# A change to a kernel

A Trainium2 kernel in Tile. Each change is traced through the code before it is run; then its result is given, and at the end why.

## The inputs

From the reference program:

~~~python
D_MODEL = 2048
BATCH = 1
SEQ = 256
DEPTH = 1
CHUNK = 64
N_MEM = 256
RET_WIDTH = D_MODEL // 2
RET_HEADS = 8
RET_HEAD_DIM = RET_WIDTH // RET_HEADS
LRU_WIDTH = D_MODEL - RET_WIDTH
LRU_BLOCKS = 8
LRU_BLOCK_DIM = LRU_WIDTH // LRU_BLOCKS
CONV_WIDTH = 4
LRU_C = 8.0
IN_COLS = 4 * RET_WIDTH + 2 * LRU_WIDTH
XATTN_HEADS = 4
XATTN_HEAD_DIM = D_MODEL // XATTN_HEADS
PEER_HEADS = 8
PEER_N_KEYS = 128
PEER_N_EXPERTS = PEER_N_KEYS * PEER_N_KEYS
PEER_QUERY_DIM = 256
PEER_HALF = PEER_QUERY_DIM // 2
PEER_TOPK = 16
PEER_BLOCK = 128
ROPE_BASE = 10000.0
NORM_EPS = 1e-6
GN_EPS = 1e-5
kernel_name = 'hybrid_retention_rglru_peer_layer'
_drawn_inputs = setup_inputs
def setup_inputs(seed: int = 0) -> dict:
    key = jax.random.key(seed)
    ks = jax.random.split(key, 32)
    f32 = jnp.float32
    L = DEPTH
    def nrm(k, shape, scale):
        return scale * jax.random.normal(k, shape, f32)
    def gain(k, shape):
        return 1.0 + 0.02 * jax.random.normal(k, shape, f32)
    lru_a = jax.random.uniform(ks[10], (L, LRU_WIDTH), f32, 0.9, 0.999)
    return {
        'x': jax.random.normal(ks[0], (BATCH, SEQ, D_MODEL), f32),
        'mem': jax.random.normal(ks[1], (BATCH, N_MEM, D_MODEL), f32),
        'mix_norm_g': gain(ks[2], (L, D_MODEL)),
        'w_in': nrm(ks[3], (L, D_MODEL, IN_COLS), D_MODEL ** -0.5),
        'ret_gn_g': gain(ks[4], (L, RET_WIDTH)),
        'conv_w': nrm(ks[5], (L, CONV_WIDTH, LRU_WIDTH), CONV_WIDTH ** -0.5),
        'conv_b': nrm(ks[6], (L, LRU_WIDTH), 0.01),
        'w_rg': nrm(ks[7], (L, LRU_BLOCKS, LRU_BLOCK_DIM, LRU_BLOCK_DIM), LRU_BLOCK_DIM ** -0.5),
        'b_rg': nrm(ks[8], (L, LRU_BLOCKS, LRU_BLOCK_DIM), 0.01),
        'w_ig': nrm(ks[9], (L, LRU_BLOCKS, LRU_BLOCK_DIM, LRU_BLOCK_DIM), LRU_BLOCK_DIM ** -0.5),
        'b_ig': nrm(ks[11], (L, LRU_BLOCKS, LRU_BLOCK_DIM), 0.01),
        'lru_lambda': jnp.log(lru_a) - jnp.log1p(-lru_a),
        'lru_norm_g': gain(ks[12], (L, LRU_WIDTH)),
        'w_out': nrm(ks[13], (L, D_MODEL, D_MODEL), D_MODEL ** -0.5),
        'xattn_norm_g': gain(ks[14], (L, D_MODEL)),
        'mem_norm_g': gain(ks[15], (L, D_MODEL)),
        'w_xq': nrm(ks[16], (L, D_MODEL, D_MODEL), D_MODEL ** -0.5),
        'w_xk': nrm(ks[17], (L, D_MODEL, D_MODEL), D_MODEL ** -0.5),
        'w_xv': nrm(ks[18], (L, D_MODEL, D_MODEL), D_MODEL ** -0.5),
        'w_xo': nrm(ks[19], (L, D_MODEL, D_MODEL), D_MODEL ** -0.5),
        'ffn_norm_g': gain(ks[20], (L, D_MODEL)),
        'peer_w_q': nrm(ks[21], (L, D_MODEL, PEER_HEADS * PEER_QUERY_DIM), D_MODEL ** -0.5),
        'peer_sub_keys': nrm(ks[22], (L, PEER_HEADS, 2, PEER_N_KEYS, PEER_HALF), PEER_HALF ** -0.5),
        'peer_u': nrm(ks[23], (L, PEER_N_EXPERTS, D_MODEL), D_MODEL ** -0.5),
        'peer_v': nrm(ks[24], (L, PEER_N_EXPERTS, D_MODEL), 0.25),
        'final_norm_g': gain(ks[25], (D_MODEL,)),
    }
def setup_inputs(seed=0):
    import zlib
    import numpy as np
    out = dict(_drawn_inputs(seed))
    spreads = {}
    factors = {'ret_gn_g': 5.348,
     'b_rg': 8.0,
     'b_ig': 8.0,
     'lru_norm_g': 3.709,
     'xattn_norm_g': 8.0,
     'mem_norm_g': 8.0,
     'ffn_norm_g': 30.352,
     'final_norm_g': 7.402}
    for name, (base, spread) in spreads.items():
        noise = np.random.default_rng([zlib.crc32(name.encode()), seed]).standard_normal(out[name].shape)
        drawn = base * np.exp(spread * noise) if base else spread * noise
        out[name] = __import__('jax').numpy.asarray(drawn.astype(out[name].dtype))
    for name, factor in factors.items():
        out[name] = (out[name] * factor).astype(out[name].dtype)
    return out
~~~

## The kernel

This version passes the check below. Parts that the changes do not touch are left out, as marked.

~~~python
from contextlib import ExitStack
import numpy as np
import concourse.bass as bass
import concourse.tile as tile
from concourse import mybir
from concourse._compat import with_exitstack
F32 = mybir.dt.float32
F32R = mybir.dt.float32r
I32 = mybir.dt.int32
U32 = mybir.dt.uint32
AF = mybir.ActivationFunctionType
ALU = mybir.AluOpType
AX = mybir.AxisListType
P = 128
D = 2048
KB = D // P
T = 256
TT = T // P
HD = 8
XH = 4
NQ = 4
QC = 32
EPS = 1e-6
GN_EPS = 1e-5
S_MIX, S_MEM, S_XAT, S_FFN = 0, 16, 32, 48
S_GN, S_CONV, S_CB, S_BR, S_BI, S_LAM, S_LG = 64, 72, 104, 112, 120, 128, 136
S_COLS = 144
RA, RB, RC = 1.1, 2.5, 1.2
ND = 3
RL, RT = 1.55, 2.2
HOLD = (26, 32, 38, 44)
HH_AT = 13
END = 4
WARM = 18
RD = 94
RS = P - RD
NS = RS * P
NCH = (RD + 7) // 8
RG = 8 * NCH
BASE = 38
NSEL = 48
OVK = NSEL - BASE
LEAD = 6
CUT = 4
EARLY = 3
ROW, LOW, TOP = 0x1FFF, 0xFFFFF, 0x3FF00000
AHEAD = 3
ENGINES = None
class Weave:
    def __init__(self):
        self.sides = []
        self.credit = 0.0
        self.rate = 1.0
    def add(self, gen):
        self.sides.append(gen)
    def pump(self, n=1.0):
        self.credit = min(self.credit + n, 3.0)
        while self.credit > 0 and self.sides:
            try:
                self.credit -= next(self.sides[0]) or 0.5
            except StopIteration:
                self.sides.pop(0)
    def drain(self):
        while self.sides:
            self.credit = 1.0
            self.pump(1)
        self.credit = 0.0
@with_exitstack
def hybrid_layer_kernel(ctx: ExitStack, tc: tile.TileContext, a: dict, out: bass.AP, dbg=None):
    nc = tc.nc
    V, A, G, PE = nc.vector, nc.scalar, nc.gpsimd, nc.tensor
    cp = ctx.enter_context(tc.tile_pool(name="cp", bufs=1))
    ws = ctx.enter_context(tc.tile_pool(name="ws", bufs=1))
    b8 = ctx.enter_context(tc.tile_pool(name="b8", bufs=2))
    rp = ctx.enter_context(tc.tile_pool(name="rp", bufs=1))
    ps = ctx.enter_context(tc.tile_pool(name="ps", bufs=2, space=bass.MemoryType.PSUM))
    dp = ctx.enter_context(tc.tile_pool(name="dp", bufs=1, space=bass.MemoryType.DRAM))
    psx = tc.tile_pool(name="psx", bufs=2, space=bass.MemoryType.PSUM)
    banks = [ps, ps, psx.__enter__(), psx]
    banks[3] = banks[2]
    ps2 = tc.tile_pool(name="ps2", bufs=4, space=bass.MemoryType.PSUM)
    ps2_ = ps2.__enter__()
    wv = Weave()
    wv.rate = RA
    def big(name):
        return b32.tile([P, KB, 2 * T], F32R, tag="big", name=name)
    def bigx(name):
        return b8.tile([P, KB, 2 * T], F32R, tag="X", name=name, bufs=1)
    def slot(tag, shape, name, dt=F32):
        return b8.tile(shape, dt, tag=tag, name=name, bufs=3 if tag == "ms" else 2)
    def mm(name):
        banks.append(banks.pop(0))
        return banks[-1].tile([P, 512], F32, tag="mm", name=name)
    def sm(name):
        return ps2_.tile([P, 512], F32, tag="sm", name=name)
    ident = cp.tile([P, P], F32, name="ident")
    iota = cp.tile([P, P], F32, name="iota")
    ones = cp.tile([P, P], F32, name="ones")
    def raw_tile(src):
        t = ws.tile([P, 1024], F32, tag="raw", name="raw", bufs=4)
        nc.sync.dma_start(t, src)
        return t
    def split(raw, hi=None, lo=None):
        if hi is None:
            hi = ws.tile([P, 1024], F32R, tag="hi", name="hi", bufs=4)
            lo = ws.tile([P, 1024], F32R, tag="lo", name="lo", bufs=3)
        A.copy(hi, raw)
        V.tensor_tensor(lo, raw, hi.bitcast(F32), op=ALU.subtract)
        return hi, lo
    def w_mms(j, hi, lo, xt, pt):
        highs = [(0, 8 * j + k) for k in range(8)]
        lows = [(1, 8 * j + k) for k in range(8)]
        for part, kb in highs + lows if j == 0 else highs[:7] + lows + highs[7:]:
            ks = slice((kb - 8 * j) * P, (kb - 8 * j + 1) * P)
            if part == 0:
                PE.matmul(pt, hi[:, ks], xt[:, kb, :], start=(kb == 0), stop=(kb == KB - 1))
            else:
                PE.matmul(pt[:, :T], lo[:, ks], xt[:, kb, :T], start=False, stop=False)
    def whalf(j, src, xt, pt, raw=None):
        hi, lo = split(raw_tile(src) if raw is None else raw)
        w_mms(j, hi, lo, xt, pt)
        wv.pump(wv.rate)
    def wblock(srcs, xt, pt):
        for j, src in enumerate(srcs):
            whalf(j, src, xt, pt)
    def wpair(w, xt, dsts, mid):
        pts = [mm("wp0"), mm("wp1")]
        for i in range(2):
            whalf(0, w[i, 0], xt, pts[i])
        mid()
        for i in range(2):
            whalf(1, w[i, 1], xt, pts[i])
            fold(pts[i], dsts[i])
    def fold(pt, dst):
        t = tp.tile([P, T], F32, tag="t1", name="fold", bufs=5)
        A.copy(t, pt[:, T:])
        V.tensor_tensor(dst, pt[:, :T], t, op=ALU.add)
    def xchunk(srcs, xt, order=range(8), hooks={}):
        p0, p1 = mm("xc0"), mm("xc1")
        n = 0
        for q in order:
# ... lines 142 to 156 left out
            n += 1
            wv.pump(wv.rate)
        return p0, p1
    def rsqrt(dst, ss, n, scale, eps):
        tag = dict(tag="t1", bufs=5) if n == T else dict(tag=f"rq{n}", bufs=2)
        ms = tp.tile([P, n], F32, name="rq_m", **tag)
        V.tensor_scalar(ms, ss, scale, eps, op0=ALU.mult, op1=ALU.add)
        s = tp.tile([P, n], F32, name="rq_s", **tag)
        A.activation(s, ms, AF.Sqrt)
        V.reciprocal(dst, s)
        V.tensor_tensor(s, dst, dst, op=ALU.mult)
        V.tensor_tensor(s, s, ms, op=ALU.mult)
        V.tensor_scalar(s, s, -0.5, 1.5, op0=ALU.mult, op1=ALU.add)
        V.tensor_tensor(dst, dst, s, op=ALU.mult)
    def held_tile(name, after):
        t = slot("ms", [P, D], name)
        V.tensor_copy(t[:, :1], after[:, :1])
        return t
    def rms_rows(src, r, name, after):
        ss4 = cp.tile([P, TT, 2], F32, name=f"{name}_ss4")
# ... lines 177 to 183 left out
        ss = cp.tile([P, TT], F32, name=f"{name}_ss")
# ... lines 185 to 187 left out
    def bcast_row(r, dst):
        dg = tp.tile([P, TT, P], F32, tag="t1", name="diag", bufs=5)
        for tt in range(TT):
            V.tensor_scalar(dg[:, tt], ident, r[:, tt:tt + 1], None, op0=ALU.mult)
        yield 1.0
        pt = sm("bc")
        PE.matmul(pt[:, :T], ones, dg.rearrange("p a b -> p (a b)"), start=True, stop=True)
        V.tensor_copy(dst, pt[:, :T])
        yield 0.3
    def split_x(dst, kb0, src4):
        A.copy(dst[:, kb0:kb0 + 4, :T], src4)
        V.tensor_tensor(dst[:, kb0:kb0 + 4, T:], src4, dst[:, kb0:kb0 + 4, :T].bitcast(F32),
                        op=ALU.subtract)
    def split_gx(dst, kb0, src4, c0):
        for k in range(src4.shape[1]):
            kb = kb0 + k
            g = small[:, c0 + kb:c0 + kb + 1]
            A.activation(dst[:, kb, :T], src4[:, k], AF.Copy, scale=g)
            V.scalar_tensor_tensor(dst[:, kb, T:], src4[:, k], g, dst[:, kb, :T].bitcast(F32),
                                   op0=ALU.mult, op1=ALU.subtract)
    pw = tc.tile_pool(name="pw", bufs=2)
    b32 = pw.__enter__()
    pa = tc.tile_pool(name="pa", bufs=1)
    tp = pa.__enter__()
    small = tp.tile([P, S_COLS], F32, name="small")
# ... lines 213 to 215 left out
    def col_block(w, i, xt, dst):
        pt = mm("wb")
        wblock([w[i, 0], w[i, 1]], xt, pt)
        fold(pt, dst)
# ... lines 220 to 222 left out
    rx = cp.tile([P, TT], F32, name="rx")
    rxb = tp.tile([P, T], F32, tag="rowb", name="rxb")
    def prep_x():
        yield from rms_rows(a["x"], rx, "rx", (xb[:, 0], xb[:, 1]))
        yield from bcast_row(rx, rxb)
    p01 = [mm("w0"), mm("w1")]
    warm0 = tp.tile([P, 16], F32, name="warm0")
# ... lines 230 to 234 left out
    r4 = [ws.tile([P, 1024], F32, tag="raw", name="raw", bufs=4) for _ in range(4)]
    h4 = [ws.tile([P, 1024], F32R, tag="hi", name="hi", bufs=4) for _ in range(4)]
    l4 = {}
    def take_x(n, k0, k1):
        nc.sync.dma_start(x4[n][:, k0:k1], a["xT"][n].rearrange("p (k t) -> p k t", t=T)[:, k0:k1])
    def take_w(n, hf):
        s = slice(512 * hf, 512 * hf + 512)
        nc.sync.dma_start(r4[n][:, s], a["w_xyg"][n % 2, n // 2][:, s])
# ... lines 243 to 250 left out
    def first_high(n, hf):
        s = slice(512 * hf, 512 * hf + 512)
        A.copy(h4[n][:, s], r4[n][:, s])
    def first_low(n, hf):
        if n not in l4:
            l4[n] = ws.tile([P, 1024], F32R, tag="lo", name="lo", bufs=3)
        s = slice(512 * hf, 512 * hf + 512)
        V.tensor_tensor(l4[n][:, s], r4[n][:, s], h4[n][:, s].bitcast(F32), op=ALU.subtract)
    def first_mms(part, kb):
        j, k = divmod(kb, 8)
        ks = slice(k * P, (k + 1) * P)
        for i in range(2):
            if part == 0:
                PE.matmul(p01[i], h4[2 * j + i][:, ks], xT[:, kb, :], start=(kb == 0), stop=(kb == KB - 1))
            else:
                PE.matmul(p01[i][:, :T], l4[2 * j + i][:, ks], xT[:, kb, :T], start=False, stop=False)
# ... lines 267 to 290 left out
    def lru():
        wv.rate = RL
        lam = tp.tile([P, 8], F32, name="lam")
        m = tp.tile([P, 8], F32, name="lam_m")
        e = tp.tile([P, 8], F32, name="lam_e")
        w = tp.tile([P, 8], F32, name="lam_w")
        x = tp.tile([P, 8], F32, tag="t1", name="lam_x", bufs=5)
        nc.sync.dma_start(x, a["small"][:, S_LAM:S_LAM + 8])
        V.tensor_scalar(m, x, -1.0, None, op0=ALU.mult)
        V.tensor_tensor(e, m, x, op=ALU.min)
        A.activation(e, e, AF.Exp)
        V.tensor_scalar(w, e, 1.0, None, op0=ALU.add)
        yield 0.8
        l = tp.tile([P, 8], F32, name="lam_l")
        z = tp.tile([P, 8], F32, name="lam_z")
# ... lines 306 to 312 left out
        V.tensor_tensor(w, w, e, op=ALU.mult)
        V.tensor_scalar(m, x, 0.0, None, op0=ALU.min)
        V.tensor_tensor(lam, m, w, op=ALU.subtract)
        V.tensor_scalar(lam, lam, -4.0, None, op0=ALU.mult)
        yield 1.5
        lt = b32.tile([P, 4, 8, T], F32, tag="big", name="lt")
# ... lines 319 to 322 left out
        for g in range(9):
            if g < 8:
# ... lines 325 to 331 left out
                wr[g] = tp.tile([P, 2, P], F32, tag="t1", name="wri", bufs=5)
# ... lines 333 to 389 left out
    def lru_fin(g):
        split_x(cat["t"], 8 + g, lru_out[0][:, g:g + 4])
        wv.credit -= 1.2
    rm = cp.tile([P, TT], F32, name="rm")
    mem = {}
    def prep_mem():
        yield from rms_rows(a["mem"], rm, "rm", (yb[:, 0], yb[:, 0]))
        rmb = tp.tile([P, T], F32, tag="t1", name="rmb", bufs=5)
# ... lines 398 to 427 left out
    def retention():
        cs = tp.tile([P, TT, 2, 64], F32, tag="t1", name="cs", bufs=5)
        nc.sync.dma_start(cs, a["cs"])
        for t in (qt, kt):
            for tt in range(TT):
# ... lines 433 to 435 left out
                m1 = tp.tile([P, 8, 64], F32, tag="t2", name="ro1", bufs=4)
                m2 = tp.tile([P, 8, 64], F32, tag="t2", name="ro2", bufs=4)
                m3 = tp.tile([P, 8, 64], F32, tag="t2", name="ro3", bufs=4)
# ... lines 439 to 448 left out
        st = tp.tile([P, TT, HD, 6], F32, name="gn_st")
        mv = tp.tile([P, TT, HD, 2], F32, name="gn_mv")
        for h in range(HD):
            hs = slice(h * P, (h + 1) * P)
            md = tp.tile([P, 384], F32, tag="md", name="md")
            nc.sync.dma_start(md, a["md"][h])
            pt = sm("qkT")
            for i, t in enumerate((qt, kt)):
                for tt in range(TT):
                    PE.transpose(pt[:, i * T + tt * P:i * T + (tt + 1) * P], t[:, tt, hs], ident)
            qk = tp.tile([P, 2, T], F32, tag="t2", name="qk", bufs=4)
            A.copy(qk, pt.rearrange("p (a b) -> p a b", a=2))
            yield 0.4
            pc = sm("ret_s")
            PE.matmul(pc[:, :T], qk[:, 1, :P], qk[:, 0, :], start=True, stop=True)
            PE.matmul(pc[:, T:T + P], qk[:, 1, P:], qk[:, 0, P:], start=True, stop=True)
            sT = tp.tile([P, 384], F32, tag="t2", name="sT", bufs=4)
            V.tensor_tensor(sT, pc[:, :384], md, op=ALU.mult)
            yield 0.6
            po = sm("ret_o")
            PE.matmul(po[:, :P], sT[:, :P], vt[:, 0, hs], start=True, stop=True)
            PE.matmul(po[:, P:T], sT[:, P:T], vt[:, 0, hs], start=True, stop=False)
            PE.matmul(po[:, P:T], sT[:, T:], vt[:, 1, hs], start=False, stop=True)
            A.copy(qt[:, :, hs], po[:, :T].rearrange("p (a b) -> p a b", a=2))
            yield 0.3
            for tt in range(TT):
                V.bn_stats(st[:, tt, h], qt[:, tt, hs])
                V.bn_aggr(mv[:, tt, h], st[:, tt, h])
        yield 0.5
        vr = tp.tile([P, TT * HD], F32, name="gn_v")
        V.tensor_copy(vr, mv.rearrange("p a h c -> p (a h) c")[:, :, 1])
        rs = tp.tile([P, TT * HD], F32, name="gn_r")
        rsqrt(rs, vr, TT * HD, 1.0, GN_EPS)
        yield 1.0
        while "gT" not in done:
            yield 3.0
        sg = kt.rearrange("p a (b c) -> p (a b) c", c=T)
        for g in range(0, 8, 4):
            A.activation(sg[:, g:g + 4], gT[:, g:g + 4], AF.Sigmoid)
            yield 1.0
            V.tensor_tensor(gT[:, g:g + 4], gT[:, g:g + 4], sg[:, g:g + 4], op=ALU.mult)
            yield 1.0
        ct = cat["t"]
        zt = None
        for h in range(HD):
            hs = slice(h * P, (h + 1) * P)
            for tt in range(TT):
                V.tensor_scalar(qt[:, tt, hs], qt[:, tt, hs], mv[:, tt, h, 0:1],
                                rs[:, tt * HD + h:tt * HD + h + 1], op0=ALU.subtract, op1=ALU.mult)
            yield 0.6
            pt = sm("retT")
            for tt in range(TT):
                PE.transpose(pt[:, tt * P:(tt + 1) * P], qt[:, tt, hs], ident)
            V.scalar_tensor_tensor(gT[:, h], pt[:, :T], small[:, S_GN + h:S_GN + h + 1], gT[:, h],
                                   op0=ALU.mult, op1=ALU.mult)
            if h % 4 == 3:
                split_x(ct, h - 3, gT[:, h - 3:h + 1])
            yield 1.2
    for b in range(8):
        if b == 0:
            wv.add(retention())
        col_block(a["w_xyg"], 16 + b, xT, gT[:, b, :])
        G.tensor_tensor(gT[:, b, :], gT[:, b, :], rxb, op=ALU.mult)
    done.add("gT")
    while "lru" not in done:
        wv.pump(1.0)
    cat["t"] = big("cat")
    mT = mem["T"]
    pt = mm("wb")
    for j in range(2):
        whalf(j, a["w_xk"][0, j], mT, pt)
        lru_fin(4 * j)
    kv = b32.tile([P, 2, KB, T], F32, tag="big", name="kv")
    mk = kv[:, 0]
    mv_ = kv[:, 1].rearrange("p k t -> p (k t)").rearrange("p (m d) -> p m d", m=TT)
    fold(pt, mk[:, 0, :])
    for b in range(1, KB):
        col_block(a["w_xk"], b, mT, mk[:, b, :])
    for n in range(4):
        p2 = xchunk([a["w_xv"][n, q] for q in range(8)], mT)
        for m in range(TT):
            A.copy(mv_[:, m, n * 512:(n + 1) * 512], p2[m])
    h = [slot("hs", [P, D], f"h{tt}") for tt in range(TT)]
    for tt in range(TT):
        nc.sync.dma_start(h[tt], a["x"][tt])
    def h_chunk(p2, n, ss, dst, g0):
        ns = slice(n * 512, (n + 1) * 512)
        for tt in range(TT):
            V.tensor_tensor(h[tt][:, ns], h[tt][:, ns], p2[tt], op=ALU.add)
        yield 1.2
        for k in range(0, 4, 2):
            pt = sm("hT")
            for kk in range(2):
                kb = 4 * n + k + kk
                for tt in range(TT):
                    PE.transpose(pt[:, kk * T + tt * P:kk * T + (tt + 1) * P],
                                 h[tt][:, kb * P:(kb + 1) * P], ident)
            for kk in range(2):
                kb = 4 * n + k + kk
                g = small[:, g0 + kb:g0 + kb + 1]
                A.activation(dst[:, kb, :T], pt[:, kk * T:(kk + 1) * T], AF.Copy, scale=g)
                V.scalar_tensor_tensor(dst[:, kb, T:], pt[:, kk * T:(kk + 1) * T], g,
                                       dst[:, kb, :T].bitcast(F32), op0=ALU.mult, op1=ALU.subtract)
            yield 1.0
        for tt in range(TT):
            j = tp.tile([P, 512], F32, tag="t2", name="sqj", bufs=4)
            A.activation(j, h[tt][:, ns], AF.Square, accum_out=ss[:, tt, n:n + 1])
        yield 0.2
    def h_rms(ss, r, name):
        s2 = cp.tile([P, TT], F32, name=f"{name}_s2")
        V.tensor_reduce(s2, ss, axis=AX.X, op=ALU.add)
        rsqrt(r, s2, TT, 1.0 / D, EPS)
        yield 1.5
    ss1 = cp.tile([P, TT, 4], F32, name="ss1")
    hT = bigx("hT")
    wv.rate = 1.0
    for n in range(4):
        p2 = xchunk([a["w_out"][n, q] for q in range(8)], cat["t"], order=(4, 5, 6, 7, 0, 1, 2, 3),
                    hooks={0: wv.drain})
        wv.add(h_chunk(p2, n, ss1, hT, S_XAT))
    rsc = cp.tile([P, TT], F32, name="rsc")
    def prep_r1():
        r1 = cp.tile([P, TT], F32, name="r1")
        yield from h_rms(ss1, r1, "r1")
        V.tensor_scalar(rsc, r1, 512.0 ** -0.5, None, op0=ALU.mult)
    qx = [slot("ms", [P, 8, T], f"qx{i}") for i in range(2)]
    oT = big("oT")
    def attend(hd):
        pt = sm("xs")
        pm = tp.tile([P, TT, T], F32, tag="t2", name="xp", bufs=4)
        mx = tp.tile([P, TT], F32, tag="xm", name="xm", bufs=2)
        sm_ = tp.tile([P, TT], F32, tag="xsum", name="xsum", bufs=2)
# ... lines 581 to 601 left out
        pT = tp.tile([P, TT, T], F32, tag="t2", name="xpT", bufs=4)
# ... lines 603 to 616 left out
    def mid_q():
        wv.drain()
        wv.add(prep_r1())
# ... lines 620 to 624 left out
    ss2 = cp.tile([P, TT, 4], F32, name="ss2")
# ... lines 626 to 629 left out
    r2 = cp.tile([P, TT], F32, name="r2")
    r2b = tp.tile([P, T], F32, tag="rowb", name="r2b")
    hd = dp.tile([TT, P, D], F32, name="hd")
    hn = dp.tile([T, D], F32, name="hn")
    qp = [slot("qs", [P, 8, T], f"qp{i}") for i in range(2)]
    xn = bigx("xn")
    kq = b32.tile([P, 8192], F32, tag="big", name="kq")
# ... lines 637 to 642 left out
    def normed():
# ... lines 644 to 648 left out
        for kb in range(0, KB + 2, 2):
            nxt = None
            if kb < KB:
                t = tp.tile([P, 2, T], F32, tag="t2", name="nrm", bufs=4)
# ... lines 653 to 668 left out
    def sub_scores(b):
        pt = sm("sub")
        for tt in range(TT):
            PE.matmul(pt[:, tt * P:(tt + 1) * P], qp[b // 8][:, b % 8, tt * P:(tt + 1) * P],
                      keys[:, b, :], start=True, stop=True)
        for tt in range(TT):
            A.activation(sub[tt][:, b, :], pt[:, tt * P:(tt + 1) * P], AF.Copy, scale=r2[:, tt:tt + 1])
        subs.add(b)
    def top16(src, vals, ids):
        for r in range(2):
            rs = slice(r * 8, r * 8 + 8)
            V.max(vals[:, rs], src)
            V.max_index(ids[:, rs], vals[:, rs], src)
            if r == 0:
                V.match_replace(src, vals[:, rs], src, -3.0e38)
    i1T, rT, gtT, key, work, sel, sel2, idx = ({} for _ in range(8))
    flag = cp.tile([P, TT], F32, name="flag")
    def route():
# ... lines 687 to 697 left out
        for tt in range(TT):
            for hh in range(8):
# ... lines 700 to 704 left out
                cand = rp.tile([P, 16, 16], F32, tag="cand", name="cand")
# ... lines 706 to 735 left out
            rr = tp.tile([P, P], F32, tag="rr", name="rr")
            tmp = tp.tile([P, P], F32, tag="gj", name="gj")
# ... lines 738 to 750 left out
            trio = pgt.tile([P, 3, P], F32, tag=f"trio{tt}", name="trio")
            A.copy(trio, pt[:, :3 * P].rearrange("p (a b) -> p a b", a=3))
            i1T[tt], rT[tt], gtT[tt] = trio[:, 0], trio[:, 1], trio[:, 2]
            key[tt] = tp.tile([P, P], F32, tag=f"key{tt}", name="key")
            work[tt] = tp.tile([P, P], F32, tag=f"work{tt}", name="work")
            if tt == 0:
                jb = pgt.tile([P, P], F32, tag="jb", name="jb")
# ... lines 758 to 776 left out
    def pick(tt, b):
        for src, dst in ((key[tt], sel[tt]), (work[tt], sel2[tt])):
            V.max(dst[:, 8 * b:8 * b + 8], src)
            V.match_replace(src, dst[:, 8 * b:8 * b + 8], src, -1.0e9)
    def rows_of(tt, s):
        n = s.stop - s.start
        t = tp.tile([P, NSEL], F32, tag="gj", name="gj")[:, :n].bitcast(U32)
        a, b, ix = sel[tt][:, s].bitcast(U32), sel2[tt][:, s].bitcast(U32), idx[tt][:, s].bitcast(U32)
        V.tensor_scalar(t, a, 31, 14, op0=ALU.logical_shift_right, op1=ALU.logical_shift_left)
        V.tensor_scalar(ix, a, ROW, None, op0=ALU.bitwise_and)
        V.tensor_tensor(ix, ix, t, op=ALU.bitwise_or)
        V.tensor_scalar(t, a, 7, TOP, op0=ALU.logical_shift_left, op1=ALU.bitwise_and)
        V.tensor_scalar(b, b, LOW, None, op0=ALU.bitwise_and)
        V.tensor_tensor(b, b, t, op=ALU.bitwise_or)
        V.scalar_tensor_tensor(sel2[tt][:, s], sel[tt][:, s], 0.0, sel2[tt][:, s], op0=ALU.is_ge, op1=ALU.mult)
    fit = cp.tile([P, TT], F32, name="fit")
    many = cp.tile([P, 1], I32, name="many")
    spl, ov = {}, {}
    def compact():
        ct = pgt.tile([P, 5, TT], F32, tag="ct", name="ct")
        cnt, more, off, end, tok = (ct[:, n] for n in range(5))
        tri = rp.tile([P, P + 1], F32, tag="cand", name="tri")
        nc.sync.dma_start(tri, a["tri"])
        for tt in range(TT):
            sel[tt] = tp.tile([P, NSEL], F32, tag=f"sel{tt}", name="sel")
            sel2[tt] = tp.tile([P, NSEL], F32, tag=f"gts{tt}", name="sel2")
            idx[tt] = tp.tile([P, NSEL], I32, tag=f"idx{tt}", name="idx")
# ... lines 804 to 806 left out
            m8 = pgt.tile([P, OVK], F32, tag="m8", name="m8")
# ... lines 808 to 814 left out
            ov[tt] = pgt.tile([P, OVK], F32, tag=f"ov{tt}", name="ov")
# ... lines 816 to 826 left out
        own = rp.tile([P, TT, P], F32, tag="eq", name="own")
        yield 0.8
        for tt in range(TT):
            cut = tp.tile([P, P], F32, tag="gj", name="cut")
# ... lines 831 to 835 left out
        spl["t"] = tp.tile([P, TT], F32, tag="spt", name="spt")
        spl["ti"] = tp.tile([P, TT], I32, tag="spti", name="spti")
        spl["i"] = tp.tile([P, TT], I32, tag="spi", name="spi")
        spl["g"] = tp.tile([P, 8], F32, tag="spg", name="spg")[:, :TT]
        for b in range(TT):
# ... lines 841 to 847 left out
            ls = pgt.tile([P, 2 * OVK + 2], F32, tag="ls", name="ls")
# ... lines 849 to 853 left out
            w1 = pgt.tile([P, 2], F32, tag="w1", name="w1")
            V.tensor_scalar(w1[:, 0:1], ls[:, 2 * OVK + 1:], -1.0, None, op0=ALU.mult)
            V.tensor_tensor(w1[:, 0:1], w1[:, 0:1], tri[:, P:], op=ALU.add)
            j1 = tp.tile([P, NSEL], F32, tag="gj", name="j1")
# ... lines 858 to 868 left out
    def turns(one, two):
        wv.rate = RB
        for x in one:
            yield x
            y = next(two, None)
            if y is not None:
                yield y
        yield from two
    ring = []
    acts = {}
    gd = dp.tile([NCH - ND, P, T // 16, 8, 16], F32, name="gd")
    def gbuild():
        prev = None
        gs = None
        for n in range(T // 4 + 1):
# ... lines 884 to 886 left out
            if n < T // 4:
                o1 = pgt.tile([P, 4, P], F32, tag="o1", name="o1", bufs=2)
                V.tensor_tensor(o1, iota[:, None, :].to_broadcast([P, 4, P]),
                                i1T[tt][:, ss, None].to_broadcast([P, 4, P]), op=ALU.is_equal)
                o2 = pgt.tile([P, 4, P], F32, tag="o2", name="o2", bufs=2)
# ... lines 892 to 897 left out
            if prev:
                o1, o2 = prev
                m = n - 1
                if m in HOLD:
                    assert "rows0" in done
                    k = HOLD.index(m)
                    late = pgt.tile([P, 1], F32, tag="late", name="late").bitcast(U32)
# ... lines 905 to 928 left out
    def width(i):
        return min(8, RD - 8 * i)
    def u_chunk(i, blocks):
        act = acts[i] = tp.tile([P, 8, T], F32, tag="act", name=f"act{i}", bufs=LEAD)
        for c in blocks:
            pt = mm("U") if i or c else pt0
            if i or c:
                wblock([a["U"][8 * i + c, j] for j in range(2)], xn, pt)
            t = tp.tile([P, T], F32, tag="fold", name="foldu", bufs=2)
            A.copy(t, pt[:, T:])
            V.tensor_tensor(t, pt[:, :T], t, op=ALU.add)
            A.activation(act[:, c, :], t, AF.Gelu_apprx_tanh)
    def v_mms(ah, al, hi, lo, q, pts, first=True, last=True):
        for part in range(2):
            for tt, pt in pts:
                t_ = slice(tt * P, (tt + 1) * P)
                for k in range(2):
                    c = 2 * q + k
                    w = slice(k * 512, (k + 1) * 512)
                    if part == 0:
                        PE.matmul(pt, ah[:, c, t_], hi[:, w], start=(first and c == 0), stop=False)
                        PE.matmul(pt, al[:, c, t_], hi[:, w], start=False, stop=False)
                    else:
                        PE.matmul(pt, ah[:, c, t_], lo[:, w], start=False, stop=(last and c == 7))
    def v_steps(i):
        for dc in (0, 3, 1, 2):
            free = dc == 3 and bool(acc4)
            kept = dc < 3 or free
            first = i == 0 or (dc == 3 and i <= acc4.get("from", NCH))
            box = []
            def products(hi, lo, q, dc=dc, kept=kept, first=first, box=box):
                if not box:
                    if dc == 3 and kept and "t" not in acc4:
                        acc4["t"] = (mm("V0"), mm("V1"))
                    box.extend(acc[dc] if dc < 3 else acc4["t"] if kept else (mm("V0"), mm("V1")))
                ah, al = ahs[i]
                v_mms(ah, al, hi, lo, q, list(enumerate(box)), first, not kept)
            def added(dc=dc, kept=kept, box=box):
                if not kept:
                    ds = slice(dc * 512, (dc + 1) * 512)
                    for tt in range(TT):
                        V.tensor_tensor(hh[tt][:, ds], hh[tt][:, ds], box[tt], op=ALU.add)
# ... lines 971 to 973 left out
    def u_steps(i):
        box = {}
        def products(hi, lo, c, j):
            if j == 0:
                box[c] = mm("U")
            w_mms(j, hi, lo, xn, box[c])
        def halved(c):
            box["t", c] = t = tp.tile([P, T], F32, tag="fold", name="foldu", bufs=2)
            A.copy(t, box[c][:, T:])
        def summed(c):
            t = box["t", c]
            V.tensor_tensor(t, box[c][:, :T], t, op=ALU.add)
        def curved(c):
            if i not in acts:
                acts[i] = tp.tile([P, 8, T], F32, tag="act", name=f"act{i}", bufs=LEAD)
            A.activation(acts[i][:, c, :], box["t", c], AF.Gelu_apprx_tanh)
        for c in range(width(i)):
            for j in range(2):
                post = {}
                if j == 1:
                    post = {1: [(lambda c=c: halved(c), lambda c=c: summed(c))],
                            2: [(lambda c=c: curved(c), None)]}
                yield a["U"][8 * i + c, j], lambda hi, lo, c=c, j=j: products(hi, lo, c, j), post
    def prep_steps(i, gap=2):
        box = []
        def gate(g, tt):
            n = width(i)
            av = acts[i][:, :n, tt * P:(tt + 1) * P].rearrange("p c (b t) -> p c b t", t=16)
            V.tensor_tensor(av, g.rearrange("p (b c t) -> p c b t", c=8, t=16)[:, :n], av, op=ALU.mult)
        def rounded(k):
            if k == 0:
                if NCH - LEAD < i < NCH - 1:
                    if "x" not in spare:
                        spare["x"] = bigx("xe").rearrange("p a b -> p (a b)").rearrange(
                            "p (n c e t) -> p n c e t", n=2, c=2, e=8)
                    box.extend((spare["x"][:, i % 2, 0], spare["x"][:, i % 2, 1]))
                else:
                    box.append(tp.tile([P, 8, T], F32R, tag="ah", name="ah"))
                    box.append(tp.tile([P, 8, T], F32R, tag="al", name="al"))
                ahs[i] = box
            s = slice(4 * k, min(4 * k + 4, width(i)))
            A.copy(box[0][:, s], acts[i][:, s])
        def left(k):
            s = slice(4 * k, min(4 * k + 4, width(i)))
            V.tensor_tensor(box[1][:, s], acts[i][:, s], box[0][:, s].bitcast(F32), op=ALU.subtract)
        reads = [] if i < ND else [
            (gd[i - ND, :, 8 * tt:8 * tt + 8].rearrange("p b c t -> p (b c t)"), lambda g, tt=tt: gate(g, tt), {})
            for tt in range(TT)]
        post = {1: [(lambda: rounded(0), None)], 1 + gap: [(None, lambda: left(0))]}
        if width(i) > 4:
            post = {1: [(lambda: rounded(0), None)], 1 + gap: [(lambda: rounded(1), lambda: left(0))],
                    1 + 2 * gap: [(None, lambda: left(1))]}
        return reads, post
    def attach(step, post):
        for n, fs in post.items():
            step[3].setdefault(n, []).extend(fs)
    def woven(main, extra, first, apart):
        main, extra = list(main), list(extra)
        for n, e in enumerate(extra):
            main.insert(first + n * apart, ("G",) + e)
        return [m if m[0] == "G" else ("W",) + m for m in main]
    def run(steps):
        raws, his, los, later, taken = {}, {}, {}, {}, set()
        spot = [ws.tile([P, 1024], F32, tag="raw", name="raw", bufs=4) for _ in range(4)]
        spot += [pct.tile([P, 1024], F32, name=f"raw{n}") for n in (4, 5)]
        staged = {}
        for tag, ts in (("al", (4, 5)), ("ah", (7, 8))):
            pair = tp.tile([P, 2, 1024], F32, tag=tag, name="early")
            staged.update({t: pair[:, n] for n, t in enumerate(ts)})
        def load(t):
            if 0 <= t < len(steps) and t not in raws and t not in taken:
                taken.add(t)
                raws[t] = staged.get(t, spot[t % 6])
                nc.sync.dma_start(raws[t], steps[t][1])
        def high(t):
            if 0 <= t < len(steps) and steps[t][0] == "W":
                his[t] = ws.tile([P, 1024], F32R, tag="hi", name="hi", bufs=4)
                A.copy(his[t], raws[t])
        def low(t):
            if 0 <= t < len(steps):
                if steps[t][0] == "W":
                    los[t] = ws.tile([P, 1024], F32R, tag="lo", name="lo", bufs=3)
                    V.tensor_tensor(los[t], raws[t], his[t].bitcast(F32), op=ALU.subtract)
                else:
                    steps[t][2](raws[t])
                del raws[t]
        for t in (0, 1, 2, 3, 4, 5, 7, 8):
# ... lines 1061 to 1063 left out
        for t in range(2):
            low(t)
            load(t + 6)
        for t, step in enumerate(steps):
            if t == HH_AT:
                done.add("hh")
# ... lines 1070 to 1085 left out
            if step[0] == "W":
                wv.pump(wv.rate)
        for t in sorted(later):
            for f in [x[0] for x in later[t]] + [x[1] for x in later[t]]:
                if f:
                    f()
    def rows(tab, tt, k):
        gat = ring[turn[0] % len(ring)]
        turn[0] += 1
        G.indirect_dma_start(gat, None, a[tab], bass.IndirectOffsetOnAxis(ap=idx[tt][:, k:k + 1], axis=0),
                             bounds_check=NS - 1, oob_is_err=False)
        return gat
    turn = [0]
    dots, coef = {}, {}
    def dot(tt, k0, n, k, gat):
        if k == 0:
            dots[tt, k0] = tp.tile([P, 8], F32, tag="dots", name="dots", bufs=3)
        V.scalar_tensor_tensor(gat, gat, 1.0, h[0], op0=ALU.mult, op1=ALU.mult,
                               accum_out=dots[tt, k0][:, k:k + 1])
        if k == n - 1:
            c = coef[tt, k0] = tp.tile([P, 8], F32, name="coef",
                                       **(dict(tag="coefl", bufs=2) if (tt, k0) in lasting else dict(tag="coef", bufs=3)))
            A.activation(c[:, :n], dots[tt, k0][:, :n], AF.Gelu_apprx_tanh)
            V.tensor_tensor(c[:, :n], c[:, :n], sel2[tt][:, k0:k0 + n], op=ALU.mult)
    def axpy(tt, k0, n, k, gat):
        assert "hh" in done
        V.scalar_tensor_tensor(hh[tt], gat, coef[tt, k0][:, k:k + 1], hh[tt], op0=ALU.mult, op1=ALU.add)
    kept_h = [0]
    def hold(tt):
        if kept_h[0] != tt:
            kept_h[0] = tt
            G.dma_start(h[0], hn[tt * P:(tt + 1) * P, :])
    closing, lasting = [], set()
    def chosen(blocks, tail=False):
# ... lines 1120 to 1132 left out
        held = []
# ... lines 1134 to 1137 left out
        for m in range(len(tasks) + AHEAD):
# ... lines 1139 to 1143 left out
            if m >= AHEAD:
# ... lines 1145 to 1149 left out
                if f is dot and not any(t[0] is dot and t[2] == tt for t in tasks[m - AHEAD + 1:]):
                    hold(min([t[2] for t in tasks[m - AHEAD + 1:] if t[0] is dot], default=tt))
                    if tail and not dots_left:
                        spill_x(0, h[0])
# ... lines 1154 to 1162 left out
    def blocks_of(tt, k0, k1):
        return [(tt, k, min(8, k1 - k)) for k in range(k0, k1, 8)]
    def fetch(dst, src, n, ix):
        G.indirect_dma_start(dst, None, src, bass.IndirectOffsetOnAxis(ap=ix, axis=0),
                             bounds_check=n - 1, oob_is_err=False)
        return dst
    def next_gat():
        turn[0] += 1
        return ring[(turn[0] - 1) % len(ring)]
    def spill_x(b, dst):
        if b == 0:
            kept_h[0] = None
        return fetch(dst, hn, T, spl["ti"][:, b:b + 1])
    def spill_dot(b, u, x):
        if b == 0:
            spl["d"] = cp.tile([P, TT], F32, name="od")
        V.scalar_tensor_tensor(u, u, 1.0, x, op0=ALU.mult, op1=ALU.mult, accum_out=spl["d"][:, b:b + 1])
    def spill_weights():
        od = spl["d"]
        A.activation(od, od, AF.Gelu_apprx_tanh)
        V.tensor_tensor(od, od, spl["g"], op=ALU.mult)
        spl["oh"] = rp.tile([P, TT, P], F32, tag="eq", name="oh")
        for b in range(TT):
            bs = slice(b, b + 1)
            V.tensor_scalar(spl["oh"][:, b], iota, spl["t"][:, bs], od[:, bs], op0=ALU.is_equal, op1=ALU.mult)
    def spill_rows():
        for b in range(TT):
            fetch(spl["v"][b], a["Vs"], NS, spl["i"][:, b:b + 1])
    def count_rest():
        pt = sm("fl")
        PE.matmul(pt[:, :TT], ones, flag, start=True, stop=True)
        more = cp.tile([P, 1], F32, name="more")
        V.tensor_reduce(more, pt[:, :TT], axis=AX.X, op=ALU.add)
        V.tensor_copy(many, more)
    def ending():
        free = [g for g in ring if all(g is not v for v in spl["v"])] + [h[0]]
        held = []
        for m in range(len(closing) + 3):
            if m >= 3:
                _, _, tt, k0, n, k = closing[m - 3]
                axpy(tt, k0, n, k, held[m - 3])
            if m < len(closing):
                _, _, tt, k0, n, k = closing[m]
                held.append(fetch(free[m % 3], a["Vs"], NS, idx[tt][:, k0 + k:k0 + k + 1]))
            if m >= 2:
                yield
    def rest():
        left = nc.values_load(many[:1, :1], min_val=0, max_val=T)
        with tc.If(left > 0):
            for tt in range(TT):
                V.tensor_scalar(fit[:, tt:tt + 1], fit[:, tt:tt + 1], 32768.0, None, op0=ALU.mult)
                far = tp.tile([P, NSEL], F32, tag="gj", name="far")[:, BASE:]
# ... lines 1215 to 1226 left out
    def v_final(i):
        ss3 = cp.tile([P, TT, 4], F32, name="ss3")
        fg = tp.tile([P, D], F32, tag="act", name="fg", bufs=LEAD)
        nc.sync.dma_start(fg, a["fg"].to_broadcast([P, D]))
        fin = tp.tile([P, 4, 512], F32, tag="act", name="fin", bufs=LEAD)
        sq = fin[:, :2]
        warm = cp.tile([P, 1], F32, name="warm")
        A.activation(warm, spl["oh"][:, 0, 0:1], AF.Sqrt, scale=0.0)
        def square(tt, dc):
            ds = slice(dc * 512, (dc + 1) * 512)
            j = sq[:, dc % 2]
            A.activation(j, hh[tt][:, ds], AF.Square, accum_out=ss3[:, tt, dc:dc + 1])
# ... lines 1239 to 1241 left out
        tiles = [(dc, q) for dc in range(4) for q in range(n)]
        raws, his, los = {}, {}, {}
        def load(t):
            if t < len(tiles):
                dc, q = tiles[t]
                raws[t] = raw_tile(a["V"][i, dc, q])
        def high(t):
            if t < len(tiles):
                dc, q = tiles[t]
                his[t] = vl[:, q, 0] if dc == 3 else ws.tile([P, 1024], F32R, tag="hi", name="hi", bufs=4)
                A.copy(his[t], raws[t])
        def low(t):
            if t < len(tiles):
                dc, q = tiles[t]
                los[t] = vl[:, q, 1] if dc == 3 else ws.tile([P, 1024], F32R, tag="lo", name="lo", bufs=3)
                V.tensor_tensor(los[t], raws[t], his[t].bitcast(F32), op=ALU.subtract)
        def added(dc):
            ds = slice(dc * 512, (dc + 1) * 512)
            for tt in range(TT):
                V.tensor_tensor(hh[tt][:, ds], hh[tt][:, ds], acc[dc][tt], op=ALU.add)
# ... lines 1262 to 1296 left out
        s3 = cp.tile([P, TT], F32, name="s3")
        rf = cp.tile([P, TT], F32, name="rf")
        for tt in range(TT):
            pt = acc4["t"][tt]
            for q in range(width(i) // 2):
                v_mms(ah, al, vl[:, q, 0], vl[:, q, 1], q, [(tt, pt)], first=False, last=False)
            PE.matmul(pt, spl["oh"][:, tt], spl["v"][tt][:, ds], start=False, stop=True)
            V.tensor_tensor(hh[tt][:, ds], hh[tt][:, ds], pt, op=ALU.add)
            square(tt, 3)
            ho = fin[:, 2 + tt]
            V.tensor_tensor(ho, hh[tt][:, ds], fg[:, ds], op=ALU.mult)
            V.tensor_reduce(s3[:, tt:tt + 1], ss3[:, tt], axis=AX.X, op=ALU.add)
            rsqrt(rf[:, tt:tt + 1], s3[:, tt:tt + 1], 1, 1.0 / D, EPS)
            rr = rf[:, tt:tt + 1]
            o = out[0, tt * P:(tt + 1) * P]
            A.activation(ho, ho, AF.Copy, scale=rr)
            A.dma_start(o[:, 1536:], ho)
            for c0 in (0, 512, 1024):
                cs_ = slice(c0, c0 + 512)
                V.tensor_scalar(hh[tt][:, cs_], hh[tt][:, cs_], rr, None, op0=ALU.mult)
                nc.sync.dma_start(o[:, cs_], hh[tt][:, cs_])
    def mid_p():
        wv.drain()
        wv.add(normed())
        wv.add(route())
    wpair(a["w_pq"], hT2, [qp[0][:, 0, :], qp[0][:, 1, :]], mid_p)
    for b in range(2, KB):
        col_block(a["w_pq"], b, hT2, qp[b // 8][:, b % 8, :])
        sub_scores(b - 2)
    while "xn" not in done:
        wv.pump(1.0)
    pt0 = mm("U")
    wblock([a["U"][0, 0], a["U"][0, 1]], xn, pt0)
    for b in (KB - 2, KB - 1):
        sub_scores(b)
    pa.__exit__(None, None, None)
    pw.__exit__(None, None, None)
    pb = tc.tile_pool(name="pb", bufs=1, reuse_waits="tile")
    tp = pb.__enter__()
    pg = tc.tile_pool(name="pg", bufs=1)
    pgt = pg.__enter__()
    done.add("pb")
    wv.add(turns(gbuild(), compact()))
    wv.rate = RT
    for i in range(LEAD):
        u_chunk(i, range(8 if i < LEAD - 1 else CUT))
        done.add(f"u{i}")
    wv.drain()
    hh = [slot("qs", [P, D], f"hh{tt}") for tt in range(TT)]
    pg.__exit__(None, None, None)
    ps2.__exit__(None, None, None)
    psx.__exit__(None, None, None)
    banks[:] = [ps]
    pc = tc.tile_pool(name="pc", bufs=1, reuse_waits="tile")
    pct = pc.__enter__()
    pj = tc.tile_pool(name="pj", bufs=1, space=bass.MemoryType.PSUM)
    pjt = pj.__enter__()
    acc = [[pjt.tile([P, 512], F32, name=f"acc{dc}{tt}") for tt in range(TT)] for dc in range(3)]
    wv.rate = RC
    wv.add(chosen(blocks_of(0, 0, BASE) + blocks_of(1, 0, BASE), True))
    stream = [u for i in range(LEAD - 1, NCH) for u in u_steps(i)][2 * CUT:]
    first = 2 * (8 - CUT) + 2 * EARLY
    steps = woven(stream[:first], [], 0, 0)
    attach(steps[6], prep_steps(0, 1)[1])
    del stream[:first]
    for i in range(NCH - 1):
        if not stream and not acc4:
            acc4["from"] = i
        reads, post = prep_steps(i + 1)
        part = woven(v_steps(i), reads, *((8, 5) if stream else (2, 5)))
        attached = woven(stream[:16], [], 0, 0)
        del stream[:16]
        attach(attached[0] if attached else part[8], post)
        steps += part + attached
    with tc.manual_schedule(engines=ENGINES):
        run(steps)
    wv.drain()
    rest()
    v_final(NCH - 1)
    pj.__exit__(None, None, None)
    pc.__exit__(None, None, None)
    pb.__exit__(None, None, None)
def _wstat(w):
    n = w.shape[1] // P
    return np.ascontiguousarray(w.reshape(2, 8, P, n, P).transpose(3, 0, 2, 1, 4)).reshape(n, 2, P, 1024)
def _xstat(w):
    n = w.shape[1] // 512
    return np.ascontiguousarray(w.reshape(8, 2, P, n, 512).transpose(3, 0, 2, 1, 4)).reshape(n, 8, P, 1024)
def _cols(v):
    return np.asarray(v).reshape(-1, P).T
def _actT(x):
    return np.ascontiguousarray(x.T.reshape(4, 4, P, T).transpose(0, 2, 1, 3)).reshape(4, P, 1024)
def _constants():
    pos = np.arange(T, dtype=np.float32)
    inv = np.float32(10000.0) ** (-np.arange(64, dtype=np.float32) / np.float32(64))
    ang = (pos[:, None] * inv.astype(np.float32)[None, :]).astype(np.float32)
    cs = np.stack([np.cos(ang.astype(np.float64)), np.sin(ang.astype(np.float64))], axis=1)
    cs = cs.astype(np.float32).reshape(TT, P, 2, 64).transpose(1, 0, 2, 3)
    t = np.arange(T)
    lag = t[None, :] - t[:, None]
    same = (t[None, :] // 64) == (t[:, None] // 64)
    keep = (same | (lag > 0)).astype(np.float64)
    gam = 1.0 - 2.0 ** (-5.0 - np.arange(HD))
    m = keep[None] * gam[:, None, None] ** np.abs(lag)[None] * 128.0 ** -0.5
    md = np.concatenate([m[:, :P, :], m[:, P:, P:]], axis=2).astype(np.float32)
    iota = np.tile(np.arange(P, dtype=np.float32), (P, 1))
    lane = np.arange(P)
    tri = np.concatenate([lane[:, None] < lane[None, :], lane[:, None]], axis=1).astype(np.float32)
    return {"cs": np.ascontiguousarray(cs), "md": np.ascontiguousarray(md), "iota": iota, "tri": tri,
            "ident": np.eye(P, dtype=np.float32)}
def arrange(i):
    i = {k: np.asarray(v) for k, v in i.items()}
    w_in = i["w_in"][0]
    d = dict(_constants())
    d["x"] = i["x"][0].reshape(TT, P, D)
    d["mem"] = i["mem"][0].reshape(TT, P, D)
    d["xT"] = _actT(i["x"][0])
    d["memT"] = _actT(i["mem"][0])
    d["small"] = np.concatenate(
# ... lines 1416 to 1439 left out
def kernel(**inputs):
# ... lines 1441 to 1445 left out
    for k, v in arrays.items():
        aps[k[3:-5]] = nc.dram_tensor(k, v.shape, mybir.dt.from_np(v.dtype), kind="ExternalInput").ap()
    out = nc.dram_tensor("out_0_dram", (1, T, D), F32, kind="ExternalOutput").ap()
# ... lines 1449 to 1453 left out
~~~

## The check

Each version is built for the chip and then run in the instruction-level simulator with its race detector on. The run must end, and the outputs must be finite and agree with the reference within bounds. A version can fail by a data race, a semaphore race, a deadlock, NaN or inf, wrong values, a read of memory that it has not written, or a refusal by the build. The simulator fills memory that was never written with NaN and refuses most reads of bytes that still belong to an earlier tile. Tile gives a tile its slot at its first write; tiles of one tag take their slots in the order in which the code first writes them, while other ready work may be reordered; a deadlock over slots is found when the kernel is built.

## Change 1, to the kernel above

~~~diff
--- before.py
+++ after.py
@@ -27,7 +27,7 @@
 S_COLS = 144
 RA, RB, RC = 1.1, 2.5, 1.2
 ND = 3
-RL, RT = 1.55, 2.2
+RL, RT, RN = 1.55, 2.2, 1.4
 HOLD = (26, 32, 38, 44)
 HH_AT = 13
 END = 4
@@ -41,7 +41,7 @@
 NSEL = 48
 OVK = NSEL - BASE
 LEAD = 6
-CUT = 4
+CUT = 6
 EARLY = 3
 ROW, LOW, TOP = 0x1FFF, 0xFFFFF, 0x3FF00000
 AHEAD = 3
@@ -507,6 +507,7 @@
     for b in range(8):
         if b == 0:
             wv.add(retention())
+            wv.rate = RN
         col_block(a["w_xyg"], 16 + b, xT, gT[:, b, :])
         G.tensor_tensor(gT[:, b, :], gT[:, b, :], rxb, op=ALU.mult)
     done.add("gT")
~~~

### Trace

1. The diff, hunk by hunk.
 - `RN = 1.4` joins `RL, RT`: a new Python constant.
 - `CUT` goes from 4 to 6. It touches `u_chunk(i, range(... CUT))`, `stream = [...][2 * CUT:]`, `first = 2 * (8 - CUT) + 2 * EARLY`, and through them the step numbers in `run`, tags `act`, `ah`, `al`, and PSUM tag `mm`.
 - `wv.rate = RN` follows `wv.add(retention())` at b == 0: pump credit for side work during the gT blocks.

2. `RN` and the rate. Could less pumping leave a consumer without its producer? Retention spins on `while "gT" not in done: yield 3.0`, and `done.add("gT")` comes after the eight blocks. The lru side is forced by `while "lru" not in done: wv.pump(1.0)`, and retention is finished by `hooks={0: wv.drain}` at the w_out products; that order starts at q = 4, so the lru half goes first. The hook's use inside `xchunk` is left out. A lower rate also makes it no likelier that `ct = cat["t"]` runs before `cat["t"] = big("cat")`. Nothing fails here on the printed lines.

3. Block coverage. NCH = (94 + 7)//8 = 12. `u_chunk(5, range(6))` makes blocks 0 to 5 of chunk 5. `u_steps(5)` has 16 steps, and the slice from 12 leaves 4 of them: blocks 6 and 7. Every block is made once. `acts[5]` already exists, so `curved` does not make it again.

4. First part of `run`. `first` = 2*2 + 6 = 10 (formerly 14). Steps 0 to 3 are chunk 5 blocks 6 and 7; steps 4 to 9 are chunk 6 blocks 0, 1, 2. `steps[6]` exists, and all of steps 0 to 9 are W. `load` stages t = 4, 5, 7, 8 as before. The v steps of chunk 0 begin at t = 10.

5. Are `ah` and `al` ready by t = 10? `prep_steps(0, 1)[1]` gives width 8 > 4: {1: rounded(0); 2: rounded(1), left(0); 3: left(1)}. Attached to step 6, these fall at 7, 8, 8, 9. The lines that file posts into `later` are left out (the middle of `run`); the offsets are taken as relative to the owning step. Products at t = 10 come after left(1), so the operands are written. That suspicion closes.

6. Tag `act`: `bufs=LEAD` = 6. `u_chunk` for i = 0 to 5 fills the six slots with act0 to act5. A seventh tile, act6, is taken in `curved(c)`: `if i not in acts: acts[i] = tp.tile(... tag="act" ...)`, first written by `A.activation(acts[i][:, c, :], ...)`. It needs the slot of act0, whose last accessors are `rounded(0)`, `rounded(1)`, `left(0)`, `left(1)` of chunk 0.

7. When is act6 first written? Chunk 6 block 0 has its j == 1 step at t = 5, and `post` puts `curved` at offset 2, so t = 7. In the passing kernel that step was t = 9 and `curved` came at 11, after left(1) at 9. Now the first write stands at 7, while rounded(1) stands at 8 and left(1) at 9.

8. Do the waits close a cycle? `curved` is an `A.activation`; `rounded(1)` is `A.copy(box[0][:, s], acts[i][:, s])` on the same engine, one step later. The Trainium skill's page on PSUM says the ScalarE queue is strict FIFO. The activation waits for act0's release; the release needs rounded(1), queued behind that activation, and left(1), which subtracts rounded(1)'s output. Could the scheduler lift rounded(1) ahead? `run(steps)` sits within `tc.manual_schedule(engines=ENGINES)`, with `ENGINES = None`, which reads as the written order being kept. Under that order the cycle is closed.

9. Could another slot be free? act1 to act5 are still to be read by later `prep_steps(i + 1)`, attached beyond t = 10. All six slots are held, so no slot frees before act0.

10. Remaining places. The `mm` accumulators rotate as before. At `HH_AT` = 13 the run is now inside the chunk-0 v steps; the `hh` load lies in left-out lines. `dc == 3` additions to `hh` come later: dc order is (0, 3, 1, 2) and chunk 0 has 16 v steps, so dc 3 starts near t = 14 or later and its `added` later still. Nothing found ahead of the slot cycle.

11. Weighing. The slot cycle on `act` is met at t = 7, is independent of data, and follows from the written order; the rate change is harmless. The only doubt is whether the manual schedule really keeps ScalarE's written order. The forecast is a deadlock over slots, found when the kernel is built.

Verdict before the run: it deadlocks (chance of passing: 8 in 100).

### Result

The version deadlocked.

~~~text
DeadlockException: Deadlock detected!
Tile raw_19210 (needed by I-19211, InstDMACopy from kernel.py::101) is waiting for a slot of tag 'raw' (without tag= or offset=, a tile's tag is its name) of pool 'ws' (bufs=4); all of that tag's slots are held by raw_11339, raw_11340, raw_11341, raw_11342.
Tile act6_11553 (needed by I-11554, InstActivation from kernel.py::990) is waiting for a slot of tag 'act' of pool 'pb' (bufs=6); all of that tag's slots are held by act0_7538, act1_8017, act2_8527, act3_9066, act4_9694, act5_10526.
If the tiles on a line above must be live at the same time, raise bufs= for their tag or give some of them another tag.
  line 1450, in kernel: with tile.TileContext(nc) as tc:
~~~

## Trying a fix

Steps 6 to 8 found this fault: `act6_11553` is the seventh tile, and `act0_7538` to `act5_10526` hold the six slots of tag `act`. The `raw_19210` line is likely a consequence. The repair must finish chunk 0's preparation before step 7 and free `ah` sooner.

~~~diff
--- before.py
+++ after.py
@@ -1039,5 +1039,5 @@
         spot += [pct.tile([P, 1024], F32, name=f"raw{n}") for n in (4, 5)]
         staged = {}
-        for tag, ts in (("al", (4, 5)), ("ah", (7, 8))):
+        for tag, ts in (("al", (4, 5)),):
             pair = tp.tile([P, 2, 1024], F32, tag=tag, name="early")
             staged.update({t: pair[:, n] for n, t in enumerate(ts)})
@@ -1059,5 +1059,5 @@
                     steps[t][2](raws[t])
                 del raws[t]
-        for t in (0, 1, 2, 3, 4, 5, 7, 8):
+        for t in range(6):
             load(t)
         for t in range(3):
@@ -1359,5 +1359,5 @@
     first = 2 * (8 - CUT) + 2 * EARLY
     steps = woven(stream[:first], [], 0, 0)
-    attach(steps[6], prep_steps(0, 1)[1])
+    attach(steps[2 * (7 - CUT)], prep_steps(0, 1)[1])
     del stream[:first]
     for i in range(NCH - 1):
~~~

Attached to step 2, the preparation ends at 5, and `act6` is written at 7. `ah` no longer stages steps 7 and 8, whose release would come too late; `al` gives up 4 and 5 likely at step 3, before `left(0)` at 4. The risk is the left-out loop: it must load step 8 after `low(2)`, as the pattern of `load(t + 6)` suggests. A timing fault hidden further on is less likely. Chance of passing: 80 in 100.

The patched version passed the check.

The pass bears out the order and the guess that the left-out loop loads step 8 in time; the patched version was not run on a chip. It cures the fault and gives up only the early loads of steps 7 and 8. "The repair must finish" early claims too much: a `curved` moved behind `left(1)` would also order the lines. No hunk was tested alone.

## Why change 1 failed

The deciding rule comes from Tile: a slot is freed only after the last use of its old tile. The order of the accesses comes from the code. Before the change, `CUT = 4` gave `first` = 14, so `curved` fell at step 11, after `left(1)` at 9. The literal in `attach(steps[6], ...)` suited that start and did not move with `CUT`.

On a chip. The build stops while the instructions are being ordered, so no program exists and nothing reaches a chip.

The trace in hindsight. The forecast was right, and steps 6 to 8 decided it.

Step 8 rested partly on a guess, that `manual_schedule` with `ENGINES = None` keeps the written order; the deadlock fits that reading. Step 5 leaned on the left-out filing of `post`, and step 10 on the left-out `hh` load. Step 2's finding that `RN` is harmless is consistent with the pass, since the patched version leaves that line alone. The trace did not foresee the `raw` wait, which is gone in the patched version although that tag still has four slots and its tiles also take the loads of steps 7 and 8; that fits a consequence of the `act` cycle.

To carry over. When a change shifts where a software-pipelined step list begins, recompute the step of the first write to each recycled slot against the steps of the old tile's last uses, especially where one side is fixed by a literal index such as `steps[6]` and both sit on one engine under a manual schedule.
